# A change to a kernel

A Trainium2 kernel in Tile. Each change is traced through the code before it is run; then its result is given, and at the end why.

## The inputs

From the reference program:

~~~python
D_MODEL = 1024
BATCH = 1
SEQ = 1024
DEPTH = 1
CHUNK = 64
Q_BLOCK = 128
PLE_DIM = 256
EPS = 1e-6
MLA_HEADS = 8
QK_NOPE = 64
QK_ROPE = 32
V_HEAD = 64
Q_LORA = 256
KV_LORA = 128
MLA_WIDTH = MLA_HEADS * V_HEAD
ROPE_THETA = 10000.0
LRU_WIDTH = D_MODEL - MLA_WIDTH
LRU_BLOCKS = 8
LRU_BLOCK = LRU_WIDTH // LRU_BLOCKS
LRU_CONV = 4
LRU_C = 8.0
D_FF = 2816
FFN_CONV = 3
IN_SPLITS = (Q_LORA, Q_LORA + KV_LORA, Q_LORA + KV_LORA + QK_ROPE,
             Q_LORA + KV_LORA + QK_ROPE + LRU_WIDTH)
IN_COLS = Q_LORA + KV_LORA + QK_ROPE + 2 * LRU_WIDTH
kernel_name = 'hybrid_mla_rglru_block'
_first_inputs = setup_inputs
~~~

The reference program's inputs, by name, type and shape:

~~~text
x: float32 [1, 1024, 1024]
p: float32 [1, 1, 1024, 256]
positions: int32 [1, 1024]
g_mix: float32 [1, 1024]
w_in: float32 [1, 1024, 1440]
g_cq: float32 [1, 256]
w_uq: float32 [1, 256, 768]
g_ckv: float32 [1, 128]
w_ukv: float32 [1, 128, 1024]
g_qn: float32 [1, 96]
g_kn: float32 [1, 96]
w_lru_conv: float32 [1, 4, 512]
b_lru_conv: float32 [1, 512]
w_lru_r: float32 [1, 8, 64, 64]
b_lru_r: float32 [1, 512]
w_lru_i: float32 [1, 8, 64, 64]
b_lru_i: float32 [1, 512]
lru_lambda: float32 [1, 512]
g_attn_out: float32 [1, 512]
g_lru_out: float32 [1, 512]
w_out: float32 [1, 1024, 1024]
g_ffn: float32 [1, 1024]
w_up: float32 [1, 1024, 5632]
w_ffn_conv: float32 [1, 3, 5632]
b_ffn_conv: float32 [1, 5632]
w_down: float32 [1, 2816, 1024]
g_ple: float32 [1, 1024]
w_ple_gate: float32 [1, 1024, 1024]
b_ple_gate: float32 [1, 1024]
w_ple: float32 [1, 256, 1024]
~~~

## The kernel

This version passes the check below. Parts that the changes do not touch are left out, as marked.

~~~python
import math
import numpy as np
import concourse.bacc as bacc
import concourse.bass as bass
import concourse.tile as tile
from concourse import mybir
from concourse.bass_utils import run_bass_kernel_spmd
from concourse.masks import make_identity
F32 = mybir.dt.float32
F32R = mybir.dt.float32r
I32 = mybir.dt.int32
AF = mybir.ActivationFunctionType
ALU = mybir.AluOpType
AX = mybir.AxisListType
PSUM = bass.MemoryType.PSUM
P = 128
S = 1024
D = 1024
HALF = 512
NT = S // P
NK = D // P
EPS = 1e-6
H = 8
NOPE, ROPE, QK = 64, 32, 96
CQ, CKV = 256, 128
A1 = CQ + CKV + ROPE
NL = 4
FF = 2816
NF = FF // P
NTMP = 4
NLRU = 13
WOUT_EARLY = 5
UNITS = 12
TURN_AT = (-14.2, -16.95, -6.2, -8.45)
PROBS_AT = (-12.7, -10.2, -9.7, -5.7, -4.45, -3.2, -5.45, -1.95)
BLOCK_AT = (-4.25, -4.12, -3.25, -1.25, -0.25, 0.0, 2.0, 2.88, 4.5, 3.5, 6.0, 6.5)
WEIGH_AT = (-2.25, -1.12, 0.25, 1.12, 1.75, 4.0, 4.5, 5.75, 6.5, 7.25, 8.0, 9.25)
EMBED_AT = (-1.0, 3.25)
MIX_AT = (4, 6, 7, 8)
INV_FREQ = [float(v) for v in 10000.0 ** (-np.arange(ROPE // 2) / (ROPE // 2))]
COLS = {}
NCOL = 0
# ... lines 43 to 48 left out
NROW = ROPE + ROPE + ROPE // 2
def pieces(value, bits):
    out = []
    for b in bits:
        e = math.floor(math.log2(abs(value)))
        q = 2.0 ** (e - b + 1)
        v = math.trunc(value / q) * q if b else value
        out.append(float(np.float32(v)))
        value -= out[-1]
    return out
class Block:
    def __init__(self, tc, i, out):
        self.tc, self.nc, self.i, self.out = tc, tc.nc, i, out
    def pool(self, name, bufs, side="left", **kw):
        cm = self.tc.tile_pool(name=name, bufs=bufs, side=side, reuse_waits="tile", **kw)
        return cm, cm.__enter__()
    def close(self, cm):
        cm.__exit__(None, None, None)
    def banks(self, **tags):
        for cm in reversed(self.c_ps):
            self.close(cm)
        self.c_ps = []
        self.tags = dict(tags, st=1)
        self.ps = {"st": self.st}
        for tag in tags:
            cm, self.ps[tag] = self.pool("ps_" + tag, 1, space=PSUM)
            self.c_ps.append(cm)
    def acc(self, tag):
        return self.ps[tag].tile([P, S if tag == "big" else HALF], F32, tag=tag, name=tag, bufs=self.tags[tag])
    def col(self, name, j=0, rows=P):
        a = COLS[name][0] + j
        return self.par[:rows, a:a + 1]
    def chain(self, out, terms, start=True, stop=True, **kw):
        for n, (w, x) in enumerate(terms):
            self.nc.tensor.matmul(out, lhsT=w, rhs=x, start=start and n == 0, stop=stop and n == len(terms) - 1, **kw)
    def split(self, src, hi, lo, pool=False):
        self.nc.scalar.copy(hi, src)
        (self.nc.gpsimd if pool else self.nc.vector).tensor_tensor(out=lo, in0=src, in1=hi.bitcast(F32), op=ALU.subtract)
    def scaled(self, src, gain, hi, lo):
        self.nc.scalar.activation(hi, src, AF.Copy, scale=gain)
        self.nc.vector.scalar_tensor_tensor(out=lo, in0=src, scalar=gain, in1=hi.bitcast(F32), op0=ALU.mult, op1=ALU.subtract)
    def wload(self, src, pool=None, tag=None, bufs=1):
        raw = self.w.tile([P, S], F32, tag="wraw", name="wraw", bufs=3)
        self.nc.sync.dma_start(out=raw, in_=src)
        if pool is None:
            hi = self.w.tile([P, S], F32R, tag="whi", name="whi", bufs=2)
            lo = self.w.tile([P, S], F32R, tag="wlo", name="wlo", bufs=2)
        else:
            hi, lo = (pool.tile([P, S], F32R, tag=tag, name="w" + z, bufs=bufs) for z in "hl")
        self.split(raw, hi, lo)
        return hi, lo
    def three(self, w, x, kw, kx):
        wh, wl = w
        xh, xl = x
        return [(wh[kw], xh[kx]), (wh[kw], xl[kx]), (wl[kw], xh[kx])]
    def stats(self, ssum, width, s=None):
        nc = self.nc
        ps = self.acc("st")
        n = HALF // P
        for t in range(n):
            nc.tensor.matmul(ps[:, t:t + 1], lhsT=ssum[:, t * P:(t + 1) * P], rhs=self.ones, start=True, stop=True)
        ms = self.nv.tile([P, n], F32, tag="ms", name="ms", bufs=2)
        nc.vector.tensor_scalar(out=ms, in0=ps[:, :n], scalar1=1.0 / width, scalar2=EPS, op0=ALU.mult, op1=ALU.add)
        if s is None:
            s = self.nv.tile([P, n], F32, tag="rs", name="rs", bufs=2)
        nc.gpsimd.tensor_tensor(out=s, in0=ms, in1=self.mhalf[:, :n], op=ALU.pow)
        return s
    def spread(self, s, tag="st"):
        nc = self.nc
        n = HALF // P
        hi, lo = (self.nv.tile([P, n], F32R, tag="s" + z, name="s" + z, bufs=2) for z in "hl")
        nc.vector.tensor_copy(hi, s)
        nc.vector.tensor_tensor(out=lo, in0=s, in1=hi.bitcast(F32), op=ALU.subtract)
        ps = self.acc(tag)
        for j, (z, t, bufs) in enumerate(((hi, "dg", 1), (lo, "sq", NTMP))):
            dg = self.n.tile([P, HALF], F32R, tag=t, name="dg", bufs=bufs)
# ... lines 125 to 128 left out
    def build(self):
        cs, self.c = self.pool("const", 1)
        self.c.tile([P, 56], F32, name="pad0")
        cv, self.nv = self.pool("small", 1)
# ... lines 133 to 136 left out
        self.banks(big=3, bc=1)
        cd, self.dr = self.pool("spill", 1, space=bass.MemoryType.DRAM)
# ... lines 139 to 151 left out
    def constants(self):
        nc, c = self.nc, self.c
        self.par = c.tile([P, NCOL], F32, name="par")
        nc.sync.dma_start(out=self.par, in_=self.i["par"])
        self.row = c.tile([P, NROW], F32, name="row")
        nc.sync.dma_start(out=self.row, in_=self.i["row"].to_broadcast([P, NROW]))
        self.pos = c.tile([P, NT], I32, name="pos")
        nc.sync.dma_start(out=self.pos, in_=self.i["pos"])
        self.ident = c.tile([P, P], F32, name="ident")
        make_identity(nc, self.ident)
        self.ones = c.tile([P, 1], F32, name="ones")
        nc.vector.memset(self.ones, 1.0)
        self.ones_r = c.tile([P, P], F32R, name="ones_r")
        nc.scalar.copy(self.ones_r, self.ones.to_broadcast([P, P]))
        self.mhalf = c.tile([P, NT * H], F32, name="mhalf")
        nc.vector.memset(self.mhalf, -0.5)
    def project(self):
# ... lines 169 to 174 left out
        ps = [self.acc("big") for _ in range(first)]
        raws = [self.w.tile([P, S], F32, tag="wraw", name="wraw", bufs=3) for _ in range(first)]
        w = [[self.w.tile([P, S], F32R, tag=f"w{z}", name=f"w{z}", bufs=2) for z in ("hi", "lo")] for _ in range(first)]
        def piece(j, a, b):
            z = slice(a * P, b * P)
            nc.sync.dma_start(out=raws[j][:, z], in_=self.i["w1b"][j][:, z])
            self.split(raws[j][:, z], *(y[:, z] for y in w[j]))
# ... lines 182 to 185 left out
        ssum = self.yss = self.yp.tile([P, S], F32, name="yss")
        for k in range(NK):
            if k == 0:
                piece(0, 0, 2)
            raw = rp.tile([P, S], F32, tag="xraw", name="xraw", bufs=4)
            x.append((xp.tile([P, S], F32R, name=f"xh{k}"), xp.tile([P, S], F32R, name=f"xl{k}")))
# ... lines 192 to 202 left out
            else:
                sq = rp.tile([P, S], F32, tag="xsq", name="xsq", bufs=2)
                nc.scalar.activation(sq, raw, AF.Square)
                (nc.gpsimd if k % 2 and k < NK - 1 else nc.vector).tensor_tensor(out=ssum, in0=ssum, in1=sq, op=ALU.add)
        self.rx, self.ry = (self.c.tile([P, NT], F32, name=n) for n in ("rx", "ry"))
        self.rb = self.yp.tile([P, S], F32, name="rb")
# ... lines 209 to 216 left out
        def input_scale():
            for h, t in enumerate(("bc", "st")):
                nc.scalar.copy(self.rb[:, h * HALF:(h + 1) * HALF], self.spread(rx[h], t))
# ... lines 220 to 224 left out
        def w1a():
            for k in range(NK):
                wr = self.w.tile([P, A1], F32, tag="wraw", name="w1raw", bufs=3)
                nc.sync.dma_start(out=wr, in_=self.i["w1a"][k])
                w1.append((ap.tile([P, A1], F32R, name=f"w1h{k}"), ap.tile([P, A1], F32R, name=f"w1l{k}")))
                self.split(wr, *w1[k])
# ... lines 231 to 235 left out
        for k in range(2):
            wr = self.w.tile([P, H * QK], F32, tag="wraw", name="uqraw", bufs=3)
            nc.sync.dma_start(out=wr, in_=self.i["w_uq"][k])
            uq.append((kp.tile([P, H * QK], F32R, name=f"uqh{k}"), kp.tile([P, H * QK], F32R, name=f"uql{k}")))
            self.scaled(wr, self.col("g_cq", k), *uq[k])
        wr = self.w.tile([P, S], F32, tag="wraw", name="ukvraw", bufs=3)
        nc.sync.dma_start(out=wr, in_=self.i["w_ukv"])
        ukv = (kp.tile([P, S], F32R, name="ukvh"), kp.tile([P, S], F32R, name="ukvl"))
        self.scaled(wr, self.col("g_ckv"), *ukv)
        self.ss = self.c.tile([P, NT, 3], F32, name="ss")
        self.rqk = self.c.tile([P, NT, 2, H], F32, name="rqk")
        self.nrq = self.c.tile([P, NT, H], F32, name="nrq")
        self.kr, self.krr = (self.c.tile([P, NT, ROPE], F32, name=n) for n in ("kr", "krr"))
        self.skv = self.c.tile([P, NT], F32, name="skv")
        self.add = self.c.tile([P, NT, 2], F32, name="add")
        cT = []
        for t in range(NT):
# ... lines 253 to 257 left out
            cr = ap.tile([P, CQ + CKV], F32, tag="cqkv", name="cqkv", bufs=2)
            nc.vector.tensor_scalar(out=cr, in0=ps[:, :CQ + CKV], scalar1=rx, scalar2=None, op0=ALU.mult)
            sq = self.n.tile([P, HALF], F32, tag="sq", name="sqa", bufs=NTMP)
# ... lines 261 to 267 left out
            cT.append([kp.tile([P, 3, P], F32R, name=f"c{z}{t}") for z in "hl"])
# ... lines 269 to 279 left out
        self.c_ew, self.ew = self.pool("ew", 1)
        self.c_qk, qkp = self.pool("qk", 1)
        self.q = [qkp.tile([P, H, QK], F32, name=f"q{t}") for t in range(NT)]
        self.k = [qkp.tile([P, H, QK], F32, name=f"k{t}") for t in range(NT)]
        self.v = [self.m1.tile([P, S], F32R, tag="m", name=f"v{t}", bufs=NK).rearrange("p (h d) -> p h d", h=H)
# ... lines 285 to 289 left out
    def softplus(self):
        nc = self.nc
        V = nc.vector
        m = lambda n: self.c.tile([P, NL], F32, name=n)
        lam = self.par[:, COLS["lam"][0]:COLS["lam"][1]]
        al, z, den, s2, acc, sp, spn, eb = m("al"), m("z"), m("den"), m("s2"), m("lacc"), m("sp"), m("spn"), m("eb")
# ... lines 296 to 313 left out
    def lru(self, x, ws, done, then, scale):
        nc, l = self.nc, self.l
        V = nc.vector
        L = lambda n, dt=F32: l.tile([P, S], dt, tag="L", name=n, bufs=NLRU)
        A = lambda n, dt=F32: l.tile([P, S], dt, tag="A", name=n, bufs=15 - NLRU)
        graw = self.w.tile([P, S], F32, tag="wraw", name="graw", bufs=3)
        nc.sync.dma_start(out=graw, in_=self.i["w_ri"])
        gw = (l.tile([P, S], F32R, name="gwh"), l.tile([P, S], F32R, name="gwl"))
        self.split(graw, *gw)
        self.y = []
        def product(n, between=None):
            if n >= 2 * NL:
                return
            w = ws.pop(0) if ws else self.wload(self.i["w1b"][n])
            done.append(self.acc("big"))
            for h in range(2):
                hs = slice(h * HALF, (h + 1) * HALF)
                self.chain(done[n][:, hs], [z for k in range(NK) for z in self.three(
                    w, x[k], (slice(None), slice(k * P, (k + 1) * P)), (slice(None), hs))])
                if between and h == 0:
                    between()
        def conv(c):
            if c == NL:
                return
            u, xc, xch, xcl = L("u"), L("xc"), L("xch", F32R), L("xcl", F32R)
            V.tensor_tensor(out=u, in0=done[2 * c], in1=self.rb, op=ALU.mult)
            nc.scalar.activation(xc, u, AF.Identity, bias=self.col("lb", c), scale=self.col("lw3", c))
            for d in (1, 2, 3):
                V.scalar_tensor_tensor(out=xc[:, d:], in0=u[:, :S - d], scalar=self.col(f"lw{3 - d}", c),
                                       in1=xc[:, d:], op0=ALU.mult, op1=ALU.add)
            self.split(xc, xch, xcl)
            return xc, xch, xcl
        def gelu_in(c):
            gl = L("gl")
            V.tensor_tensor(out=gl, in0=done[2 * c + 1], in1=self.rb, op=ALU.mult)
            return gl
# ... lines 350 to 352 left out
        for c in range(NL):
# ... lines 354 to 356 left out
            for j, b in ((0, "b_r"), (1, "b_i")):
                g = slice((2 * c + j) * P, (2 * c + j + 1) * P)
                o = L(b)
                for h in range(2):
                    hs = slice(h * HALF, (h + 1) * HALF)
                    ps = self.acc("st" if h else "bc")
                    self.chain(ps, self.three(gw, (xch, xcl), (slice(None), g), (slice(None), hs)))
                    nc.scalar.activation(o[:, hs], ps, AF.Sigmoid, bias=self.col(b, c))
                gates.append(o)
# ... lines 366 to 387 left out
            self.y.append(self.dr.tile([P, 2, S], F32, name=f"y{c}"))
# ... lines 389 to 396 left out
    def rope_tables(self):
        nc, c = self.nc, self.c
        V = nc.vector
        hr = ROPE // 2
        posf = c.tile([P, NT], F32, name="posf")
# ... lines 402 to 404 left out
        r = rp.tile(shape, F32, name="r")
        V.tensor_tensor(out=r, in0=posf.unsqueeze(2).to_broadcast(shape),
                        in1=self.row[:, 2 * ROPE:].unsqueeze(1).to_broadcast(shape), op=ALU.mult)
        n = [rp.tile(shape, F32, name=f"n{j}") for j in range(2)]
        magic = 1.5 * 2.0 ** 23
        big = 2 * math.pi * 4096
        P7 = pieces(big, [7, 7, 7, 7, 7, 24])
        P12 = pieces(2 * math.pi, [12, 12, 24])
        def turns(out, unit):
            V.tensor_scalar(out=out, in0=r, scalar1=1.0 / unit, scalar2=magic, op0=ALU.mult, op1=ALU.add)
            V.tensor_scalar(out=out, in0=out, scalar1=-magic, scalar2=None, op0=ALU.add)
        def take(j, piece):
            V.scalar_tensor_tensor(out=r, in0=n[j], scalar=-piece, in1=r, op0=ALU.mult, op1=ALU.add)
# ... lines 418 to 429 left out
        sin, cos, m = (rp.tile(shape, F32, name=z) for z in ("sin", "cos", "m"))
# ... lines 431 to 436 left out
        for j, nm in enumerate("qk"):
            g = self.row[:, j * ROPE:(j + 1) * ROPE]
            g1, g2 = (g[:, a * hr:(a + 1) * hr].unsqueeze(1).to_broadcast(shape) for a in range(2))
            C = self.yp.tile([P, NT, ROPE], F32, name="C" + nm)
            Sn = self.yp.tile([P, NT, ROPE], F32, name="S" + nm)
# ... lines 442 to 447 left out
    def token_scales(self, g):
        nc = self.nc
        V = nc.vector
# ... lines 451 to 459 left out
        tmp = self.n.tile([P, HALF], F32, tag="sq", name="krt", bufs=NTMP)[:, :NT // 2 * ROPE].rearrange("p (t d) -> p t d", d=ROPE)
# ... lines 461 to 464 left out
    def rsqrt(self, out, x, tmp):
        nc = self.nc
        V = nc.vector
        nc.scalar.activation(tmp, x, AF.Sqrt)
        V.reciprocal(out=out, in_=tmp)
        V.scalar_tensor_tensor(out=tmp, in0=out, scalar=-0.5, in1=out, op0=ALU.mult, op1=ALU.mult)
        V.tensor_tensor(out=tmp, in0=tmp, in1=x, op=ALU.mult)
        V.scalar_tensor_tensor(out=out, in0=tmp, scalar=1.5, in1=out, op0=ALU.add, op1=ALU.mult)
    def qkv(self, t, c, uq, ukv):
        nc, n = self.nc, self.n
        V, G = nc.vector, nc.gpsimd
        hr = ROPE // 2
        bc = lambda a, w: a.unsqueeze(1).to_broadcast([P, H, w])
        ms = self.nv.tile([P, 2, H], F32, tag="hms", name="hms", bufs=2)
        skv = self.skv[:, t:t + 1]
        q, k, v = self.q[t], self.k[t], self.v[t]
        for j in range(2):
# ... lines 482 to 487 left out
            sq = n.tile([P, HALF], F32, tag="sq", name="sqq", bufs=NTMP)
# ... lines 489 to 495 left out
        sq = n.tile([P, HALF], F32, tag="sq", name="sqk", bufs=NTMP)
        nc.scalar.activation(sq, pkv[0], AF.Square, scale=skv)
# ... lines 498 to 500 left out
        tmp = self.nv.tile([P, 2, H], F32, tag="htmp", name="htmp", bufs=2)
        r = self.rqk[:, t]
        self.rsqrt(r, ms, tmp)
        if t == NT - 1:
            nc.scalar.activation(tmp, tmp, AF.Exp, scale=0.0)
        rk = r[:, 1, :]
        nc.gpsimd.tensor_scalar(out=self.nrq[:, t, :], in0=r[:, 0, :], scalar1=-1.0, scalar2=1.0, op0=ALU.mult, op1=ALU.mult)
        V.scalar_tensor_tensor(out=k[:, :, :NOPE], in0=pkv[0].rearrange("p (h d) -> p h d", d=NOPE), scalar=skv,
                               in1=rk.unsqueeze(2).to_broadcast([P, H, NOPE]), op0=ALU.mult, op1=ALU.mult)
# ... lines 510 to 516 left out
        tmp = n.tile([P, HALF], F32, tag="sq", name="rot", bufs=NTMP)
# ... lines 518 to 522 left out
    def attention(self):
        nc = self.nc
        V = nc.vector
        self.c_at, atp = self.pool("attn", 1, side="right")
        ct, tp = self.pool("att_t", 1, side="right")
        ksc = self.c.tile([P, 1], F32, name="ksc")
        V.tensor_tensor(out=ksc, in0=self.col("g_qn"), in1=self.col("g_kn"), op=ALU.mult)
        V.tensor_scalar(out=ksc, in0=ksc, scalar1=float(QK ** -0.5), scalar2=None, op0=ALU.mult)
        self.at = [atp.tile([P, S], F32, name=f"at{c}") for c in range(NL)]
        self.banks(p0=1, p1=1, p2=1, big=2)
        self.rot, self.obank = ["p0", "p1", "st"], "p2"
        self.pp = [self.wload(self.i["pT"][k]) for k in range(2)]
        self.e = []
        self.tp = tp
        self.ksc = ksc
        self.qb = [[tp.tile([QK + NT * (j == 0), HALF], F32R, name=f"qT{j}{g}") for j in range(2)] for g in range(2)]
        self.kb = [[tp.tile([QK + NT * (j == 0), S], F32R, name=f"kT{j}{g}") for j in range(2)] for g in range(2)]
        mask = self.w.tile([P, S], F32, tag="wraw", name="mask", bufs=3)
        nc.sync.dma_start(out=mask[QK:QK + NT], in_=self.i["mask"][0])
        for g in range(2):
            nc.scalar.copy(self.qb[g][0][QK:QK + NT], mask[QK:QK + NT, g * HALF:(g + 1) * HALF])
        mask = self.w.tile([P, S], F32, tag="wraw", name="mask", bufs=3)
        nc.sync.dma_start(out=mask[QK:QK + NT], in_=self.i["mask"][1])
        for g in range(2):
            nc.scalar.copy(self.kb[g][0][QK:QK + NT], mask[QK:QK + NT])
        self.kT, self.qT = {}, {}
        self.pr, self.pt, self.o, self.ssum, self.rs = {}, {}, {}, {}, {}
        blocks = [(g, kt) for g in range(2) for kt in range(4 * g + 3, -1, -1)]
        jobs = []
        for h in range(H):
            for at, f, args in ([(x, self.turn, a) for x, a in zip(TURN_AT, (("k", 0), ("q", 0), ("k", 1), ("q", 1)))]
                                + [(x, self.probs, (qt,)) for x, qt in zip(PROBS_AT, (3, 2, 1, 0, 7, 6, 5, 4))]
                                + [(x, self.turn_probs, a) for x, a in zip(BLOCK_AT, blocks)]
# ... lines 556 to 558 left out
        for at, f, args in zip(MIX_AT, (self.mix_attn, self.mix_attn, self.mix_lru, self.mix_attn), ((0, 0), (1, 0), (0,), (2, 0))):
            jobs.append((UNITS * (H - 1) + at, f, args))
        for c in range(NK):
            for h in range(2):
                jobs.append((UNITS * c + EMBED_AT[h], self.embed, (c, h)))
        for _, f, args in sorted(jobs, key=lambda j: j[0]):
            f(*args)
        self.close(ct)
        self.c_wo, self.wop = self.pool("wout", 1, side="right")
        self.wo = [self.wload(self.i["w_out"][c]) for c in range(2)]
        self.load_wout(range(2, WOUT_EARLY))
        self.mix_attn(3, 0)
    def open_m0(self):
        self.close(self.c_qk)
        self.c_m0, m0 = self.pool("m0", 1)
        self.m = (m0, self.m1)
        self.mx = [[None] * 2 for _ in range(NK)]
    def turned(self):
        self.rot.append(self.rot.pop(0))
        return self.acc(self.rot[-1])
    def turn(self, h, what, g):
        nc, tp = self.nc, self.tp
        ps = self.turned()
# ... lines 582 to 591 left out
    def probs(self, h, qt):
        nc = self.nc
        V = nc.vector
# ... lines 595 to 603 left out
        st = self.nv.tile([P, 3], F32, tag="st", name="st", bufs=6)
        pr = self.tp.tile([P, HALF * np_], F32, tag=f"pr{np_}", name="pr", bufs=4)
# ... lines 606 to 608 left out
        nc.scalar.activation(pv, pv, AF.Exp, bias=st[:, 0:1], scale=-1.0, accum_out=st[:, 1:2])
# ... lines 610 to 612 left out
    def turn_probs(self, h, g, kt):
        nc = self.nc
        j0 = max(0, kt - 4 * g)
        ps = self.turned()
        for j in range(j0, 4):
            nc.tensor.transpose(out=ps[:, j * P:(j + 1) * P], in_=self.pr[h, 4 * g + j][:, kt * P:(kt + 1) * P],
                                identity=self.ident)
        ph = self.tp.tile([P, HALF], F32R, tag="ph", name="ph", bufs=4)
        pl = self.tp.tile([P, HALF], F32R, tag="pl", name="pl", bufs=4)
        a = j0 * P
        self.split(ps[:, a:], ph[:, a:], pl[:, a:])
        self.pt[h, g, kt] = a, ph, pl
    def weigh(self, h, g, kt):
# ... lines 626 to 635 left out
        if kt == 0:
            b = slice(64 * (h % 2), 64 * (h % 2) + 64)
            oc, om = (self.tp.tile([P, HALF], F32, tag=z, name=z, bufs=1) for z in ("oc", "om"))
# ... lines 639 to 641 left out
    def mix(self):
        nc = self.nc
        self.banks(at=3, lru=3, bc=1)
        self.c_x1, x1p = self.pool("x1", 1)
        self.x1 = [[x1p.tile([P, HALF], F32, name=f"x1_{k}{h}") for h in range(2)] for k in range(NK)]
        self.r1 = x1p.tile([P, S], F32, name="r1")
        self.xs = [self.dr.tile([P, S], F32, name=f"xs{k}") for k in range(NK)]
# ... lines 649 to 652 left out
        for h in range(2):
            rl[h] = self.wop.tile([P, HALF], F32, name=f"rl{h}")
            nc.scalar.copy(rl[h], self.spread(self.ry[:, 4 * h:4 * h + 4], "bc"))
        for h in range(2):
# ... lines 657 to 661 left out
            part = lambda c, ks: [z for k in ks for z in self.three(
                ws[c], mx[k][h], (slice(None), slice(k * P, (k + 1) * P)), slice(None))]
            at = []
            for c in range(NK + 2):
                if c < NK:
                    ps = self.acc("lru")
                    self.chain(ps, part(c, range(NL, NK)))
                    V.tensor_tensor(out=ps, in0=ps, in1=rl[h], op=ALU.mult)
                    V.tensor_tensor(out=self.x1[c][h], in0=ps, in1=self.x1[c][h], op=ALU.add)
                    at.append(self.acc("at"))
                    self.chain(at[c], part(c, range(NL)))
                if c == 1:
                    self.measure("at", h, NL * P)
                if c == 2:
                    self.scale("at", h)
                    if h == 0:
                        for k in range(NL):
                            self.mix_attn(k, 1)
                if c >= 2:
                    o, x = at[c - 2], self.x1[c - 2][h]
                    V.tensor_tensor(out=o, in0=o, in1=self.r1[:, hs], op=ALU.mult)
                    V.tensor_tensor(out=x, in0=o, in1=x, op=ALU.add)
                    nc.sync.dma_start(out=self.xs[c - 2][:, hs], in_=x)
                    self.square(("x1", h), c - 2, x)
                if h == 1:
                    if c == 2:
                        self.measure("x1", 0, D)
                        for z, u in ((0, 0), (1, 0), (0, 1)):
                            self.fetch(u, z)
                    if c == 3:
                        self.scale("x1", 0)
                    if 4 <= c < 8:
                        for k in (c - 4, c):
                            self.normed(k, 0)
                            self.operand(("B21" if k >= NL else "B11", k % NL), self.x1[k][0], self.m[0])
                            self.finish_operand()
# ... lines 698 to 701 left out
    def load_wout(self, cs):
        for c in cs:
            wr = self.w.tile([P, S], F32, tag="wraw", name="woraw", bufs=3)
            self.nc.sync.dma_start(out=wr, in_=self.i["w_out"][c])
            self.wo.append((self.wop.tile([P, S], F32R, name=f"woh{c}"), self.wop.tile([P, S], F32R, name=f"wol{c}")))
            self.split(wr, *self.wo[c])
    def pair(self, h):
        m = self.m[h].tile([P, S], F32R, tag="m", name="m", bufs=NK)
        return m[:, :HALF], m[:, HALF:]
    def mix_lru(self, h):
        for c in range(NL):
            m = self.m[h].tile([P, S], F32R, tag="m", name="m", bufs=NK)
            self.nc.sync.dma_start(out=m.bitcast(F32).rearrange("p (j t) -> p j t", j=2),
                                   in_=self.y[c][:, :, h * HALF:(h + 1) * HALF])
            self.mx[NL + c][h] = m[:, :HALF], m[:, HALF:]
    def mix_attn(self, c, h):
        x = self.at[c][:, h * HALF:(h + 1) * HALF]
        self.mx[c][h] = self.pair(h)
        self.scaled(x, self.col("g_attn", c), *self.mx[c][h])
        self.square(("at", h), c, x)
    def square(self, key, k, x, pool=False):
        nc = self.nc
        if k == 0:
            sq = self.n.tile([P, HALF], F32, tag="ssum", name="ssum", bufs=2)
        else:
            sq = self.n.tile([P, HALF], F32, tag="sq", name="sq", bufs=NTMP)
        nc.scalar.activation(sq, x, AF.Square)
        if k == 0:
            self.ssum[key] = sq
        else:
            (nc.gpsimd if pool else nc.vector).tensor_tensor(out=self.ssum[key], in0=self.ssum[key], in1=sq, op=ALU.add)
    def gained(self, k, h, gain, key, pool=False):
        self.h[k][h] = self.pair(h)
        self.scaled(self.x1[k][h], self.col(gain, k), *self.h[k][h])
        self.square((key, h), k, self.x1[k][h], pool)
    def measure(self, what, h, width):
        self.rs[what, h] = self.stats(self.ssum.pop((what, h)), width)
    def scale(self, what, h):
        self.nc.scalar.copy(self.r1[:, h * HALF:(h + 1) * HALF], self.spread(self.rs.pop((what, h))))
    def open_up(self):
        self.order = [(0, 1), (0, 2), (1, 1), (1, 2), (2, 1)] + [(u, p) for p in (5, 6, 7, 3, 4) for u in range(2)]
        for u in range(2, NF):
            self.order += [(u, p) for p in (1, 5, 6, 2, 7, 3, 4) if (u, p) not in self.order]
        self.raw, self.B, self.A, self.S, self.bank, self.kept, self.U = {}, {}, {}, {}, {}, {}, {}
        self.epilogue, self.half_done = [], None
        self.g = [self.dr.tile([P, S], F32, name=f"g{j}") for j in range(NF)]
    def fetch(self, u, z):
        if u >= NF:
            return
        if u % 2 and z:
            r = self.up.tile([P, S], F32, tag="raw", name="raw", bufs=1)
        else:
            r = self.w.tile([P, S], F32, tag="wraw", name="wraw", bufs=3)
        self.nc.sync.dma_start(out=r, in_=self.i["w_up"][2 * u + z])
        self.raw[u, z] = r
    def normed(self, k, h):
        x = self.x1[k][h]
        self.nc.vector.scalar_tensor_tensor(out=x, in0=x, scalar=self.col("g_ffn", k), in1=self.r1[:, h * HALF:(h + 1) * HALF],
                                            op0=ALU.mult, op1=ALU.mult)
    def operand(self, key, src, pool, tag="m", bufs=NK):
        t = pool.tile([P, S], F32R, tag=tag, name="B", bufs=bufs)
        self.B[key] = t[:, :HALF], t[:, HALF:]
        self.nc.scalar.copy(t[:, :HALF], src)
        self.finish_operand()
        self.half_done = key, src
    def finish_operand(self):
        if self.half_done:
            key, src = self.half_done
            hi, lo = self.B[key]
            self.nc.vector.tensor_tensor(out=lo, in0=src, in1=hi.bitcast(F32), op=ALU.subtract)
            self.half_done = None
    def weights(self, i):
        if i >= len(self.order):
            return
        u, p = self.order[i]
        V = self.nc.vector
        a = lambda z, k: self.raw[u, z][:, k * HALF:(k + 1) * HALF]
        S_ = lambda t: self.up.tile([P, HALF], F32, tag=t, name=t, bufs=2)
        if (u, p) == (2, 1):
            src = self.n.tile([P, HALF], F32, tag="ssum", name="a2", bufs=2)
            self.nc.sync.dma_start(out=src, in_=self.i["w_up"][2 * u][:, :HALF])
        elif p in (1, 2, 4):
            src = a(p // 4, (p + 1) % 2 if p < 4 else 1)
        elif p == 5:
            src = self.S[u, 1] = S_("s")
            V.tensor_tensor(out=src, in0=a(1, 0), in1=a(1, 1), op=ALU.add)
        elif p == 6:
            src = self.S[u, 2] = S_("s2")
            V.tensor_tensor(out=src, in0=self.S.pop((u, 1)), in1=a(0, 0), op=ALU.subtract)
        elif p == 7:
            src = S_("s")
            V.tensor_tensor(out=src, in0=a(0, 0), in1=a(1, 0), op=ALU.subtract)
        elif p == 3:
            src = S_("s")
            V.tensor_tensor(out=src, in0=a(0, 1), in1=self.S.pop((u, 2)), op=ALU.subtract)
        if i % 6 < 4:
            t = self.w.tile([P, S], F32R, tag=("whi", "wlo")[i % 2], name="A", bufs=2)
        else:
            t = self.up.tile([P, S], F32R, tag="A", name="A", bufs=2)
        self.A[i] = src, t[:, :HALF], t[:, HALF:]
        self.nc.scalar.copy(t[:, :HALF], src)
        if p == 3 and u != 1:
            self.fetch(u + 2, 0)
    def finish_weights(self, i):
        if i >= len(self.order):
            return
        src, hi, lo = self.A[i]
        self.nc.vector.tensor_tensor(out=lo, in0=src, in1=hi.bitcast(F32), op=ALU.subtract)
        u, p = self.order[i]
        if p == 4:
            self.fetch(u + 2, 1)
            if u == 0:
                self.fetch(3, 0)
    def product(self, i):
        u, p = self.order[i]
        b = {2: 1, 5: 3, 3: 3}.get(p, 2)
        if p in (1, 2, 5):
            self.bank[u, b] = self.acc(f"b{b}")
        _, hi, lo = self.A.pop(i)
        x = {1: "B11", 2: "B21", 3: "B22", 4: "T4", 5: "T1", 6: "T2", 7: "T3"}[p]
        self.chain(self.bank[u, b], [q for k in range(NL) for q in self.three(
            (hi, lo), self.B[x, k], (slice(None), slice(k * P, (k + 1) * P)), slice(None))],
            start=p in (1, 2, 5), skip_group_check=True)
    def keep(self, u, b, pool, tag, bufs):
        t = pool.tile([P, HALF], F32, tag=tag, name="keep", bufs=bufs)
        self.nc.scalar.copy(t, self.bank[u, b])
        return t
    def out_tile(self, u, z):
        if (u, z) not in self.U:
            self.U[u, z] = self.fp.tile([P, S], F32, tag=f"U{z}", name=f"U{z}", bufs=2)
        return self.U[u, z]
    def sums(self, u, p):
        V = self.nc.vector
# ... lines 835 to 849 left out
    def finish_unit(self):
        nc = self.nc
        V = nc.vector
# ... lines 853 to 856 left out
        if n < 2:
            t = self.u[u, n] = self.fp.tile([P, S], F32, tag=f"u{n}", name=f"u{n}", bufs=2)
# ... lines 859 to 867 left out
    def ffn(self):
        nc = self.nc
        V = nc.vector
        self.banks(b1=2, b2=3, b3=2)
        cu, self.up = self.pool("up", 1, side="right")
        self.u = {}
        x1, m1 = self.x1, self.m[1]
        raw = self.up.tile([P, S], F32, tag="raw", name="raw", bufs=1)
        nc.sync.dma_start(out=raw, in_=self.i["w_up"][3])
        self.raw[1, 1] = raw
        W, W2, M = self.weights, self.finish_weights, self.product
        def run(i):
            M(i)
            if self.order[i][1] != 2:
                self.sums(*self.order[i])
        def T(n, k):
            lo, hi = x1[k], x1[k + NL]
            sub = lambda out, a, b: V.tensor_tensor(out=out, in0=a, in1=b, op=ALU.subtract)
            if n == 1:
                self.normed(k, 1)
                sub(lo[0], lo[1], lo[0])
                self.operand(("T1", k), lo[0], m1)
            elif n == 2:
                self.normed(k + NL, 1)
                self.finish_operand()
                sub(lo[0], hi[1], lo[0])
                self.operand(("T2", k), lo[0], m1)
            elif n == 3:
                sub(lo[1], hi[1], lo[1])
                self.operand(("T3", k), lo[1], self.up, "B", 3 * NL)
            elif n == 5:
                self.operand(("B22", k), hi[1], self.up, "B", 3 * NL)
            elif n == 4:
                sub(hi[0], hi[0], lo[0])
                self.operand(("T4", k), hi[0], self.up, "B", 3 * NL)
        run(0)
        W(4)
        W(5)
        self.measure("x1", 1, D)
        W2(4)
        W2(5)
        run(1)
        W(6)
        W2(6)
        self.scale("x1", 1)
        W(7)
        run(2)
        run(3)
        T(1, 0)
        T(1, 1)
        W2(7)
        T(1, 2)
        T(1, 3)
        run(4)
        W(8)
        T(2, 0)
        W2(8)
        run(5)
        T(2, 1)
# ... lines 927 to 980 left out
    def start_down(self):
        self.dw, self.dg = {}, {}
        for n in range(2):
            self.load_down(n)
    def load_down(self, n):
        h, j = divmod(n, NF)
        if h == 2:
            return
        g = self.n.tile([P, HALF], F32, tag="sq", name="graw", bufs=NTMP)
        self.nc.sync.dma_start(out=g, in_=self.g[j][:, h * HALF:(h + 1) * HALF])
        self.dw[n] = self.wload(self.i["w_down"][j])
        self.dg[n] = self.pair(1)
        self.split(g, *self.dg[n])
    def down(self):
        nc = self.nc
        V = nc.vector
# ... lines 997 to 999 left out
        self.x1 = [[x1p.tile([P, HALF], F32, name=f"x1_{k}{h}") for h in range(2)] for k in range(NK)]
        self.r1 = x1p.tile([P, S], F32, name="r1")
        self.h = [[None] * 2 for _ in range(NK)]
        self.wg = []
        for h in range(2):
            hs = slice(h * HALF, (h + 1) * HALF)
            ps = [self.acc("dn" if c < 7 else "st") for c in range(NK)]
            for j in range(NF):
                n = h * NF + j
                self.load_down(n + 2)
                if j % 2 and j // 2 < NK:
                    nc.sync.dma_start(out=self.x1[j // 2][h], in_=self.xs[j // 2][:, hs])
                if h and j % 2 and j // 2 < NK:
                    self.wg.append(self.wload(self.i["w_gate"][j // 2], gp, f"wg{j // 2}", 2))
                w, g = self.dw.pop(n), self.dg.pop(n)
                for c in range(NK):
                    self.chain(ps[c], self.three(w, g, (slice(None), slice(c * P, (c + 1) * P)), slice(None)),
                               start=j == 0, stop=j == NF - 1, skip_group_check=True)
                    if j == NF - 1:
                        V.tensor_tensor(out=self.x1[c][h], in0=ps[c], in1=self.x1[c][h], op=ALU.add)
            for c in range(NK):
                self.gained(c, h, "g_ple", "x2", pool=True)
        self.c_ff = cg
    def embed(self, c, h):
        nc = self.nc
        if h == 0:
            r = self.w.tile([P, 2 * P], F32, tag="wraw", name="praw", bufs=3)
            nc.sync.dma_start(out=r, in_=self.i["w_ple"][c])
            we = self.ew.tile([P, HALF], F32R, tag="ew", name="ew", bufs=3)
            self.we = we[:, :2 * P], we[:, 2 * P:]
            self.split(r, *self.we, pool=True)
            self.e.append(self.dr.tile([P, S], F32, name=f"e{c}"))
        hs = slice(h * HALF, (h + 1) * HALF)
        ps = self.turned()
        self.chain(ps, [q for k in range(2) for q in self.three(self.we, self.pp[k], (slice(None), slice(k * P, (k + 1) * P)),
                                                                (slice(None), hs))])
        o = self.w.tile([P, HALF], F32, tag="wraw", name="eo", bufs=3)
        nc.scalar.copy(o, ps)
        nc.sync.dma_start(out=self.e[c][:, hs], in_=o)
    def ple(self):
        nc = self.nc
        V = nc.vector
        self.banks(gt=7)
        ws, es, wait = self.wg, {}, []
        scaled = 0
        for n, (h, c) in enumerate((h, c) for h in range(2) for c in range(NK)):
            es[h, c] = self.w.tile([P, HALF], F32, tag=("whi", "wlo")[c % 2], name="e", bufs=2)
            nc.sync.dma_start(out=es[h, c], in_=self.e[c][:, h * HALF:(h + 1) * HALF])
            cuts = (0, HALF) if n < 2 * NK - 1 else (0, HALF // 2, HALF)
            for a, b in zip(cuts, cuts[1:]):
                ps = self.acc("gt")[:, :b - a]
                self.chain(ps, [q for k in range(NK) for q in self.three(
                    ws[c], self.h[k][h], (slice(None), slice(k * P, (k + 1) * P)), (slice(None), slice(a, b)))])
                wait.append((h, c, slice(h * HALF + a, h * HALF + b), ps))
            if n in (0, 3):
                self.measure("x2", n // 3, D)
            if n in (1, 4):
                self.scale("x2", n // 3)
                scaled += 1
            for h, c, z, ps in [x for x in wait if x[0] < scaled]:
                g = self.n.tile([P, HALF], F32, tag="sq", name="gate", bufs=NTMP)[:, :z.stop - z.start]
                V.tensor_tensor(out=g, in0=ps, in1=self.r1[:, z], op=ALU.mult)
                nc.scalar.activation(g, g, AF.Sigmoid, bias=self.col("b_gate", c))
                V.tensor_tensor(out=g, in0=g, in1=es[h, c][:, z.start - h * HALF:z.stop - h * HALF], op=ALU.mult)
                V.tensor_tensor(out=g, in0=g, in1=self.x1[c][h][:, z.start - h * HALF:z.stop - h * HALF], op=ALU.add)
                nc.sync.dma_start(out=self.out[c][:, z], in_=g)
            wait = [x for x in wait if x[0] >= scaled]
        self.close(self.c_ff)
        self.close(self.c_x1)
        self.close(self.c_m0)
        self.close(self.c_ew)
        self.close(self.c_m1)
def block_kernel(tc, i, out):
    Block(tc, i, out).build()
# ... lines 1074 to 1078 left out
    def cols(a):
        return np.asarray(a).reshape(-1, P).T
    def blocks(w):
        w = np.asarray(w)
        k, n = w.shape
        return c(w.reshape(k // P, P, n // P, P).transpose(2, 1, 0, 3).reshape(n // P, P, k))
    par = np.zeros((P, NCOL), f32)
    def setc(name, v):
        a, b = COLS[name]
        par[:v.shape[0], a:b] = v
# ... lines 1089 to 1099 left out
    mask = np.zeros((2, NT, S), f32)
# ... lines 1101 to 1113 left out
    up = blocks(w_up[0])
    up = c(up.reshape(2, NF, P, D).transpose(1, 0, 2, 3).reshape(2 * NF, P, D))
# ... lines 1116 to 1125 left out
def kernel(**inputs):
    ins = layout(**inputs)
    nc = bacc.Bacc("TRN2", target_bir_lowering=False, num_devices=1, dynamic_dma_scratch_size=1024)
    i = {k: nc.dram_tensor(k, v.shape, mybir.dt.from_np(v.dtype), kind="ExternalInput").ap() for k, v in ins.items()}
    out = nc.dram_tensor("out_0_dram", (NK, P, S), F32, kind="ExternalOutput").ap()
    with tile.TileContext(nc) as tc:
        block_kernel(tc, i, out)
    r = run_bass_kernel_spmd(nc, [ins], core_ids=[0])
    o = r.results[0]["out_0_dram"]
    return np.ascontiguousarray(np.asarray(o).reshape(D, S).T).reshape(1, S, D)
~~~

## The check

Each version is built for the chip and then run in the instruction-level simulator with its race detector on. The run must end, and the outputs must be finite and agree with the reference within bounds. A version can fail by a data race, a semaphore race, a deadlock, NaN or inf, wrong values, a read of memory that it has not written, or a refusal by the build. The simulator fills memory that was never written with NaN and refuses most reads of bytes that still belong to an earlier tile. Tile gives a tile its slot at its first write; tiles of one tag take their slots in the order in which the code first writes them, while other ready work may be reordered; a deadlock over slots is found when the kernel is built. The race detector takes semaphore waits and drains, with what follows from them, as order. Queue order serves between TensorE's matmuls and transposes, except in the row-tile case below; on another engine it does not order a compute instruction's write after an earlier compute instruction's read, whatever the distance. It also counts as data races, when nothing orders them, two engines on one PSUM bank and 32-partition quadrant, reads included; two matmuls from different row tiles of one tiling mode into one bank and quadrant; and two Pool instructions in which different Q7 cores both read or both write the same 16 partitions, the cores being counted from each operand's start partition. A wait on an engine's compute instruction covers its earlier compute instructions. Most reads of SBUF or PSUM bytes last written under another tensor's name are refused, padding included.

## Change 1, to the kernel above

~~~diff
--- before.py
+++ after.py
@@ -35,7 +35,7 @@
 PROBS_AT = (-12.7, -10.2, -9.7, -5.7, -4.45, -3.2, -5.45, -1.95)
 BLOCK_AT = (-4.25, -4.12, -3.25, -1.25, -0.25, 0.0, 2.0, 2.88, 4.5, 3.5, 6.0, 6.5)
 WEIGH_AT = (-2.25, -1.12, 0.25, 1.12, 1.75, 4.0, 4.5, 5.75, 6.5, 7.25, 8.0, 9.25)
-EMBED_AT = (-1.0, 3.25)
+EMBED_AT = -1.0
 MIX_AT = (4, 6, 7, 8)
 INV_FREQ = [float(v) for v in 10000.0 ** (-np.arange(ROPE // 2) / (ROPE // 2))]
 COLS = {}
@@ -203,7 +203,7 @@
             else:
                 sq = rp.tile([P, S], F32, tag="xsq", name="xsq", bufs=2)
                 nc.scalar.activation(sq, raw, AF.Square)
-                (nc.gpsimd if k % 2 and k < NK - 1 else nc.vector).tensor_tensor(out=ssum, in0=ssum, in1=sq, op=ALU.add)
+                nc.vector.tensor_tensor(out=ssum, in0=ssum, in1=sq, op=ALU.add)
         self.rx, self.ry = (self.c.tile([P, NT], F32, name=n) for n in ("rx", "ry"))
         self.rb = self.yp.tile([P, S], F32, name="rb")
         for k, j in ((k, j) for k in range(NK) for j in range(first)):
@@ -357,7 +357,13 @@
             for j, b in ((0, "b_r"), (1, "b_i")):
                 g = slice((2 * c + j) * P, (2 * c + j + 1) * P)
                 o = L(b)
-                for h in range(2):
+                if c == NL - 1 and j:
+                    ps = self.acc("big")
+                    for h in range(2):
+                        hs = slice(h * HALF, (h + 1) * HALF)
+                        self.chain(ps[:, hs], self.three(gw, (xch, xcl), (slice(None), g), (slice(None), hs)))
+                    nc.scalar.activation(o, ps, AF.Sigmoid, bias=self.col(b, c))
+                for h in range(2 if c < NL - 1 or not j else 0):
                     hs = slice(h * HALF, (h + 1) * HALF)
                     ps = self.acc("st" if h else "bc")
                     self.chain(ps, self.three(gw, (xch, xcl), (slice(None), g), (slice(None), hs)))
@@ -501,8 +507,6 @@
         tmp = self.nv.tile([P, 2, H], F32, tag="htmp", name="htmp", bufs=2)
         r = self.rqk[:, t]
         self.rsqrt(r, ms, tmp)
-        if t == NT - 1:
-            nc.scalar.activation(tmp, tmp, AF.Exp, scale=0.0)
         rk = r[:, 1, :]
         nc.gpsimd.tensor_scalar(out=self.nrq[:, t, :], in0=r[:, 0, :], scalar1=-1.0, scalar2=1.0, op0=ALU.mult, op1=ALU.mult)
         V.scalar_tensor_tensor(out=k[:, :, :NOPE], in0=pkv[0].rearrange("p (h d) -> p h d", d=NOPE), scalar=skv,
@@ -531,24 +535,26 @@
         self.at = [atp.tile([P, S], F32, name=f"at{c}") for c in range(NL)]
         self.banks(p0=1, p1=1, p2=1, big=2)
         self.rot, self.obank = ["p0", "p1", "st"], "p2"
-        self.pp = [self.wload(self.i["pT"][k]) for k in range(2)]
-        self.e = []
+        self.embedded(0, [self.w.tile([P, S], F32R, tag=t, name="pp", bufs=2) for t in ("whi", "wlo")])
+        self.e = [self.dr.tile([P, S], F32, name=f"e{c}") for c in range(NK)]
         self.tp = tp
         self.ksc = ksc
         self.qb = [[tp.tile([QK + NT * (j == 0), HALF], F32R, name=f"qT{j}{g}") for j in range(2)] for g in range(2)]
         self.kb = [[tp.tile([QK + NT * (j == 0), S], F32R, name=f"kT{j}{g}") for j in range(2)] for g in range(2)]
-        mask = self.w.tile([P, S], F32, tag="wraw", name="mask", bufs=3)
-        nc.sync.dma_start(out=mask[QK:QK + NT], in_=self.i["mask"][0])
-        for g in range(2):
-            nc.scalar.copy(self.qb[g][0][QK:QK + NT], mask[QK:QK + NT, g * HALF:(g + 1) * HALF])
-        mask = self.w.tile([P, S], F32, tag="wraw", name="mask", bufs=3)
-        nc.sync.dma_start(out=mask[QK:QK + NT], in_=self.i["mask"][1])
-        for g in range(2):
-            nc.scalar.copy(self.kb[g][0][QK:QK + NT], mask[QK:QK + NT])
+        mask = [self.w.tile([P, S], F32, tag="wraw", name="mask", bufs=3) for _ in range(2)]
+        for j in range(2):
+            nc.sync.dma_start(out=mask[j][QK:QK + NT], in_=self.i["mask"][j])
+        def hide(g):
+            nc.scalar.copy(self.qb[g][0][QK:QK + NT], mask[0][QK:QK + NT, g * HALF:(g + 1) * HALF])
+            nc.scalar.copy(self.kb[g][0][QK:QK + NT], mask[1][QK:QK + NT])
+        def tables():
+            t = self.nv.tile([P, 2, H], F32, tag="htmp", name="tab", bufs=2)
+            nc.scalar.activation(t[:, 0, :], self.mhalf[:, :H], AF.Exp)
+        hide(0)
         self.kT, self.qT = {}, {}
         self.pr, self.pt, self.o, self.ssum, self.rs = {}, {}, {}, {}, {}
         blocks = [(g, kt) for g in range(2) for kt in range(4 * g + 3, -1, -1)]
-        jobs = []
+        jobs = [(TURN_AT[0] + .1, tables, ()), (TURN_AT[0] + .2, hide, (1,))]
         for h in range(H):
             for at, f, args in ([(x, self.turn, a) for x, a in zip(TURN_AT, (("k", 0), ("q", 0), ("k", 1), ("q", 1)))]
                                 + [(x, self.probs, (qt,)) for x, qt in zip(PROBS_AT, (3, 2, 1, 0, 7, 6, 5, 4))]
@@ -559,15 +565,13 @@
         for at, f, args in zip(MIX_AT, (self.mix_attn, self.mix_attn, self.mix_lru, self.mix_attn), ((0, 0), (1, 0), (0,), (2, 0))):
             jobs.append((UNITS * (H - 1) + at, f, args))
         for c in range(NK):
-            for h in range(2):
-                jobs.append((UNITS * c + EMBED_AT[h], self.embed, (c, h)))
+            jobs.append((UNITS * c + EMBED_AT, self.embed, (c, 0)))
         for _, f, args in sorted(jobs, key=lambda j: j[0]):
             f(*args)
         self.close(ct)
         self.c_wo, self.wop = self.pool("wout", 1, side="right")
         self.wo = [self.wload(self.i["w_out"][c]) for c in range(2)]
         self.load_wout(range(2, WOUT_EARLY))
-        self.mix_attn(3, 0)
     def open_m0(self):
         self.close(self.c_qk)
         self.c_m0, m0 = self.pool("m0", 1)
@@ -662,39 +666,42 @@
             part = lambda c, ks: [z for k in ks for z in self.three(
                 ws[c], mx[k][h], (slice(None), slice(k * P, (k + 1) * P)), slice(None))]
             at = []
-            for c in range(NK + 2):
+            for c in range(NK + 3):
                 if c < NK:
                     ps = self.acc("lru")
                     self.chain(ps, part(c, range(NL, NK)))
                     V.tensor_tensor(out=ps, in0=ps, in1=rl[h], op=ALU.mult)
                     V.tensor_tensor(out=self.x1[c][h], in0=ps, in1=self.x1[c][h], op=ALU.add)
+                if h == 0 and c == 1:
+                    self.mix_attn(3, 0)
+                if h == 1 and c == 1:
+                    self.measure("x1", 0, D)
+                if 1 <= c <= NK:
                     at.append(self.acc("at"))
-                    self.chain(at[c], part(c, range(NL)))
-                if c == 1:
+                    self.chain(at[c - 1], part(c - 1, range(NL)))
+                if h == 1 and c == 2:
+                    self.scale("x1", 0)
+                    for z, u in ((0, 0), (1, 0), (0, 1)):
+                        self.fetch(u, z)
+                if c == 2:
                     self.measure("at", h, NL * P)
-                if c == 2:
+                if c == 3:
                     self.scale("at", h)
                     if h == 0:
                         for k in range(NL):
                             self.mix_attn(k, 1)
-                if c >= 2:
-                    o, x = at[c - 2], self.x1[c - 2][h]
+                if c >= 3:
+                    o, x = at[c - 3], self.x1[c - 3][h]
                     V.tensor_tensor(out=o, in0=o, in1=self.r1[:, hs], op=ALU.mult)
                     V.tensor_tensor(out=x, in0=o, in1=x, op=ALU.add)
-                    nc.sync.dma_start(out=self.xs[c - 2][:, hs], in_=x)
-                    self.square(("x1", h), c - 2, x)
+                    nc.sync.dma_start(out=self.xs[c - 3][:, hs], in_=x)
+                    self.square(("x1", h), c - 3, x)
                 if h == 1:
-                    if c == 2:
-                        self.measure("x1", 0, D)
-                        for z, u in ((0, 0), (1, 0), (0, 1)):
-                            self.fetch(u, z)
-                    if c == 3:
-                        self.scale("x1", 0)
+                    for k in {2: (0,), 3: (1, 2), 4: (3,), 5: (4,), 6: (5,), 7: (6,), 8: (7,)}.get(c, ()):
+                        self.normed(k, 0)
+                        self.operand(("B21" if k >= NL else "B11", k % NL), self.x1[k][0], self.m[0])
+                        self.finish_operand()
                     if 4 <= c < 8:
-                        for k in (c - 4, c):
-                            self.normed(k, 0)
-                            self.operand(("B21" if k >= NL else "B11", k % NL), self.x1[k][0], self.m[0])
-                            self.finish_operand()
                         self.weights(c - 4)
                         self.finish_weights(c - 4)
         self.close(self.c_wo)
@@ -900,28 +907,35 @@
             elif n == 4:
                 sub(hi[0], hi[0], lo[0])
                 self.operand(("T4", k), hi[0], self.up, "B", 3 * NL)
+        self.embedded(1, [self.up.tile([P, S], F32R, tag="B", name="pp", bufs=3 * NL) for _ in range(2)])
         run(0)
+        run(1)
+        self.measure("x1", 1, D)
         W(4)
+        W2(4)
         W(5)
-        self.measure("x1", 1, D)
-        W2(4)
+        W(6)
+        self.embed(0, 1, "b3")
+        self.embed(1, 1, "b3")
+        self.scale("x1", 1)
         W2(5)
-        run(1)
-        W(6)
         W2(6)
-        self.scale("x1", 1)
         W(7)
+        W2(7)
         run(2)
+        self.embed(2, 1, "b3")
+        self.embed(3, 1, "b3")
         run(3)
-        T(1, 0)
-        T(1, 1)
-        W2(7)
-        T(1, 2)
-        T(1, 3)
+        for k in range(NL):
+            T(1, k)
+        self.embed(4, 1, "b3")
+        self.embed(5, 1, "b3")
         run(4)
         W(8)
         T(2, 0)
         W2(8)
+        self.embed(6, 1, "b3")
+        self.embed(7, 1, "b3")
         run(5)
         T(2, 1)
         T(2, 2)
@@ -1007,6 +1021,8 @@
             for j in range(NF):
                 n = h * NF + j
                 self.load_down(n + 2)
+                if h and 1 <= j <= NK:
+                    self.gained(j - 1, 0, "g_ple", "x2", pool=True)
                 if j % 2 and j // 2 < NK:
                     nc.sync.dma_start(out=self.x1[j // 2][h], in_=self.xs[j // 2][:, hs])
                 if h and j % 2 and j // 2 < NK:
@@ -1017,25 +1033,38 @@
                                start=j == 0, stop=j == NF - 1, skip_group_check=True)
                     if j == NF - 1:
                         V.tensor_tensor(out=self.x1[c][h], in0=ps[c], in1=self.x1[c][h], op=ALU.add)
-            for c in range(NK):
-                self.gained(c, h, "g_ple", "x2", pool=True)
+        for c in range(NK):
+            self.gained(c, 1, "g_ple", "x2", pool=True)
         self.c_ff = cg
-    def embed(self, c, h):
-        nc = self.nc
-        if h == 0:
-            r = self.w.tile([P, 2 * P], F32, tag="wraw", name="praw", bufs=3)
-            nc.sync.dma_start(out=r, in_=self.i["w_ple"][c])
+    def embedded(self, h, tiles):
+        self.pp = []
+        for k, t in enumerate(tiles):
+            raw = self.n.tile([P, HALF], F32, tag="sq", name="praw", bufs=NTMP)
+            self.nc.sync.dma_start(out=raw, in_=self.i["pT"][k][:, h * HALF:(h + 1) * HALF])
+            self.pp.append((t[:, :HALF], t[:, HALF:]))
+            self.split(raw, *self.pp[k])
+    def embed(self, c, h, tag=None):
+        nc = self.nc
+        if tag:
+            r = self.n.tile([P, HALF], F32, tag="sq", name="eraw", bufs=NTMP)[:, :2 * P]
+        else:
+            r = self.w.tile([P, 2 * P], F32, tag="wraw", name="eraw", bufs=3)
+        nc.sync.dma_start(out=r, in_=self.i["w_ple"][c])
+        if tag:
+            we = self.up.tile([P, S], F32R, tag="B", name="ew", bufs=3 * NL)
+        else:
             we = self.ew.tile([P, HALF], F32R, tag="ew", name="ew", bufs=3)
-            self.we = we[:, :2 * P], we[:, 2 * P:]
-            self.split(r, *self.we, pool=True)
-            self.e.append(self.dr.tile([P, S], F32, name=f"e{c}"))
-        hs = slice(h * HALF, (h + 1) * HALF)
-        ps = self.turned()
-        self.chain(ps, [q for k in range(2) for q in self.three(self.we, self.pp[k], (slice(None), slice(k * P, (k + 1) * P)),
-                                                                (slice(None), hs))])
-        o = self.w.tile([P, HALF], F32, tag="wraw", name="eo", bufs=3)
+        we = we[:, :2 * P], we[:, 2 * P:HALF]
+        self.split(r, *we, pool=not tag)
+        ps = self.acc(tag) if tag else self.turned()
+        self.chain(ps, [q for k in range(2) for q in self.three(we, self.pp[k], (slice(None), slice(k * P, (k + 1) * P)),
+                                                                slice(None))])
+        if tag:
+            o = self.n.tile([P, HALF], F32, tag="sq", name="eo", bufs=NTMP)
+        else:
+            o = self.w.tile([P, HALF], F32, tag="wraw", name="eo", bufs=3)
         nc.scalar.copy(o, ps)
-        nc.sync.dma_start(out=self.e[c][:, hs], in_=o)
+        nc.sync.dma_start(out=self.e[c][:, h * HALF:(h + 1) * HALF], in_=o)
     def ple(self):
         nc = self.nc
         V = nc.vector
@@ -1053,7 +1082,7 @@
                 wait.append((h, c, slice(h * HALF + a, h * HALF + b), ps))
             if n in (0, 3):
                 self.measure("x2", n // 3, D)
-            if n in (1, 4):
+            if n in (2, 5):
                 self.scale("x2", n // 3)
                 scaled += 1
             for h, c, z, ps in [x for x in wait if x[0] < scaled]:
~~~

### Trace

1. The hunks, in order.
- `EMBED_AT` becomes a scalar.
- In `project`, every `ssum` add is on VectorE.
- In `lru`, the last `b_i` gate uses one two-bank `big` tile.
- In `qkv`, the final dummy `Exp` goes.
- In `attention`, `pp` becomes half-width in one `whi` and one `wlo` tile. `e` is created up front, both masks are held, `hide` and `tables` are new, and there is one embed per c. `mix_attn(3, 0)` leaves.
- In `mix`, the `at` chains lag by one trip, and measures, scales and operands move.
- In `ffn`, the second half of the embeds runs on `b3`, tag `B` and tag `sq`, and W/W2 are reordered.
- In `down`, `gained(.,0)` moves into the h=1 loop.
- `embedded` is new and `embed` is rewritten.
- In `ple`, `scale` moves to n=2 and n=5.

2. `project`: same operands and same tile. A VectorE add over SBUF is legal, and Tile tracks the chain on `ssum`. No effect beyond the engine.

3. `lru`: does a fourth `big` tile have to be live at c=3, j=1? `big=3` gives 6 banks; with `bc` and `st` that makes 8. The product tiles end at `done[7]`, since `product` returns at n >= 8. `done[6]` is read in `conv(3)`, which makes `xch`, so it is finished. At most `done[7]` still waits for `gelu_in(3)`, plus the new tile. Each `ps[:, hs]` is a separate 2 KiB bank with its own `start`, so no group clears another. The `[P, S]` activation spans two banks; the Trainium skill's advanced-details page allows one instruction to read several banks. `o` is written whole. The order of the calls around it is left out, but two live of three leaves room.

4. `qkv` and `tables`: the removed `Exp` wrote `tmp` after `rsqrt` had used it, and the printed lines read it no more. The new one reads `self.mhalf[:, :H]`, memset in `constants`, and writes `t[:, 0, :]`; both are 8 wide. Nothing reads `t`. exp(-0.5) is finite.

5. Masks: is a mask row read before it is written? `hide(0)` precedes all jobs. The sorted jobs start -16.95 (q,0), -14.2 (k,0), -14.1 `tables`, -14.0 `hide(1)`, -12.7 `probs(3)`. `hide(1)` writes rows 96:104 of `qb[1][0]` and `kb[1][0]` before the first `probs` of head 0 and long before head 1. The insides of `turn` and `probs` are left out, but every `probs` comes later. Two masks hold two of three `wraw` slots; the first embed, at -1.0, comes after both are released.

6. `pp` in attention: `embedded(0, ...)` loads `pT[k][:, :HALF]` into `sq` tiles and splits into `t[:, :HALF]` and `t[:, HALF:]`. It takes one `whi` and one `wlo` slot. `wo[0]` can take the others and `wo[1]` waits for `pp`, whose last reader is the embed at 83, issued earlier. No cycle. `embed` indexes `wh[:, k*P:(k+1)*P]` and the 512-wide `xh[:, :]`, so the output is [128, 512], one bank.

7. `mix`, h=0. c=0: `lru` part only. c=1: the second `lru` part, then `mix_attn(3, 0)` fills `mx[3][0]`, then `at[0] = part(0, range(4))`. So the new pair is written before its first read, and its `square` precedes `measure("at", 0)` at c=2. `m0` holds 2+4+1+1 = 8 tiles. c=3: `at[2]` is created with `at[0]`, `at[1]` live, three of three; `scale("at")`, then `at[0]` is consumed. c=4: `at[3]` takes the freed slot. c=8: `at[7]`. c=10 consumes `at[7]`, which `range(NK + 3)` reaches. Index `c - 3` is in range throughout.

8. `ssum` has two slots. at,0 is measured at c=2; at,1 and x1,0 open at c=3. In h=1, x1,0 is measured at c=1, at,1 at c=2, and x1,1 opens at c=3. All eight x1,0 squares were issued in h=0. `rs` never holds more than two.

9. `r1` in h=1: `scale("x1", 0)` at c=2 overwrites columns 0:512, whose at,0 readers all belong to h=0. `normed(0, 0)` follows in the same trip. The dictionary covers k=0; 1,2; 3; 4; 5; 6; 7, each once. The eight `m0` operands replace `mx[.][0]`, last read in h=0. The `xs` DMA of those `x1` tiles was issued earlier, and Tile orders the overwrite after it.

10. `weights(0)` at c=4 wants a `whi` slot from `ws[0]` or `ws[1]`. Their last chains now fall at c=1 and c=2 of h=1, still earlier.

11. `ffn` operand slots: W(4) and W(5) use `A` (two). W(6) takes `whi`, freed by `run(0)`; W(7) takes `wlo`, freed by `run(1)`; W(8) takes `whi`, freed by `run(2)`. `S[0,1]` and `S[1,1]` fill the two `s` slots, and W(7) pops the first into `s2`. W2(5), W2(6) and W2(7) each precede their products. `a2` comes after x1,1 is measured.

12. Tag `B`: 12 slots. `pp` takes 2 and the eight `ew` take 8, ten in all before any T3, B22 or T4 tile. Later operands wait only for embeds already issued, so there is no circular wait.

13. Bank `b3`: the only user in `order` before the last embed would be p=5, and (0,5) is `run(5)`. Embeds 6 and 7 precede it. Two banks rotate, each freed by `nc.scalar.copy(o, ps)`. PSUM is 2+3+2+1 = 8. `eraw` and `eo` use `sq`, four slots, each released by its own split or DMA.

14. Pending operand: T(1,3) leaves `half_done`; `embed` never touches it, `run(4)` reads B11 only, and T(2,0) calls `finish_operand` before `run(5)` needs T1.

15. `down`: `gained(j-1, 0)` at j=1..8 reads `x1[k][0]`, complete at the end of h=0. It writes `m0`, while `dg` uses `m1`. The DMA of that loop writes `x1[.][1]`. No PSUM is involved, so the held `st` bank is not needed. Both x2 sums exist before `ple`.

16. `ple`: at n=2 three `gt` banks of seven wait; `es` uses two `whi` and one `wlo`. The second scale at n=5 comes before h=1 starts at n=8. `e[c]` has both halves written, h=0 in attention and h=1 in `ffn`.

17. Weighing: no fault was found. The riskiest new access is the tag `B` and `b3` sharing in `ffn`, closed by the placement of `self.embed(7, 1, "b3")` before `run(5)` and by `bufs=3 * NL`. Left-out parts of `lru`, `mix` and `turn` leave some doubt. The forecast is a pass.

Verdict before the run: it passes the check (chance of passing: 84 in 100).

### Result

The version passed the check. It also gave the right result on a Trainium2 chip.

## Why change 1 passed

A near version deadlocked:

~~~text
DeadlockException: Deadlock detected!
Tile raw_5428 (needed by I-5429, InstDMACopy from kernel.py::762) is waiting for a slot of tag 'raw' (without tag= or offset=, a tile's tag is its name) of pool 'up' (bufs=1); all of that tag's slots are held by raw_5005.
Tile ew_5250 (needed by I-5251, InstTensorCopy from kernel.py::85) is waiting for a slot of tag 'ew' (without tag= or offset=, a tile's tag is its name) of pool 'ew' (bufs=3); all of that tag's slots are held by keep_5030, keep_5129, keep_5236.
[cut]
~~~

From that version to this one:

~~~diff
--- before.py
+++ after.py
@@ -1051,6 +1051,9 @@
             r = self.w.tile([P, 2 * P], F32, tag="wraw", name="eraw", bufs=3)
         nc.sync.dma_start(out=r, in_=self.i["w_ple"][c])
-        we = self.ew.tile([P, HALF], F32R, tag="ew", name="ew", bufs=3)
-        we = we[:, :2 * P], we[:, 2 * P:]
+        if tag:
+            we = self.up.tile([P, S], F32R, tag="B", name="ew", bufs=3 * NL)
+        else:
+            we = self.ew.tile([P, HALF], F32R, tag="ew", name="ew", bufs=3)
+        we = we[:, :2 * P], we[:, 2 * P:HALF]
         self.split(r, *we, pool=not tag)
         ps = self.acc(tag) if tag else self.turned()
~~~

The easiest place to break was the weight tile of the eight second-half embeds that now run inside `ffn`. In the near version each took `self.ew.tile([P, HALF], F32R, tag="ew", name="ew", bufs=3)`. Its message says that `ew_5250` waits for a slot of tag `ew` while `keep_5030`, `keep_5129` and `keep_5236` hold all three. Those are `keep` tiles, copies of product banks, so in this phase `ffn` uses the `ew` pool as storage. Likely their last readers sit in later `sums`, behind the waiting embed; those calls and the cut end of the message are not shown.

The differing line gives tagged embeds `self.up.tile([P, S], F32R, tag="B", name="ew", bufs=3 * NL)`. Tag `B` has 12 slots. Two go to `pp` and eight to the embeds, ten in all, before the first T3, B22 or T4 operand asks for one. Each is released by a chain already issued, so no wait turns back on itself. `we[:, 2 * P:HALF]` keeps the low half 256 columns wide in the wider tile. The rule, that a tile waits until a holder of its tag is released when all of that tag's slots are held, comes from the message.

The trace in hindsight. Step 12 decided it: 2 + 8 = 10 of 12 `B` slots, with the holders released by work already issued. Step 13 supports it, since `order[5]`, which is (0, 5), is the first product on `b3` and follows the last embed. The trace never asked what else holds tag `ew` during `ffn`, which is the hazard that the near version met; it closed the risk only through the new tag. Step 3 rested partly on left-out `lru` calls, step 5 on left-out parts of `turn` and `probs`, and step 10 on the left-out definition of `ws`. The pass settles those doubts for this version, and the chip run gave the right result.

To carry over. When work moves into a later phase, list every tile that holds each tag it requests there, including tiles of other names such as `keep`, and check that the tag's `bufs` leave a slot free or that a holder is released by work that does not itself wait, directly or through other work, for the request.
